# A change to a kernel

A Trainium2 kernel in Tile. Each change is traced through the code before it is run; then its result is given, and at the end why.

## The inputs

From the reference program:

~~~python
D_MODEL = 1024
BATCH = 1
SEQ = 512
DEPTH = 1
HEAD_DIM = 64
ROPE_DIM = HEAD_DIM // 4
ROPE_THETA = 500000.0
NORM_EPS = 1e-6
ATTN_SCALE = HEAD_DIM ** -0.5
NSA_HEADS = 8
NSA_GROUPS = 2
NSA_REP = NSA_HEADS // NSA_GROUPS
CMP_LEN = 32
CMP_STRIDE = 16
CMP_HIDDEN = 256
SEL_BLOCK = 64
SEL_TOPN = 8
WINDOW = 512
WIN_QBLOCK = 128
NSA_QCHUNK = 64
MOBA_HEADS = 8
MOBA_BLOCK = 256
MOBA_TOPK = 3
MOBA_QCHUNK = 16
PAD_MULT = 256
D_FF = ((-(-8 * D_MODEL // 3)) + 255) // 256 * 256
PLE_DIM = 256
IN_SPLITS = ((NSA_HEADS * HEAD_DIM,) + (NSA_GROUPS * HEAD_DIM,) * 6 + (3 * NSA_HEADS,)
             + (MOBA_HEADS * HEAD_DIM,) * 3 + (D_MODEL, D_MODEL))
IN_COLS = sum(IN_SPLITS)
IN_CUTS = tuple(int(c) for c in np.cumsum(IN_SPLITS)[:-1])
kernel_name = 'hybrid_nsa_moba_swiglu_ple'
_drawn_inputs = setup_inputs
def setup_inputs(seed: int = 0) -> dict:
    key = jax.random.key(seed)
    ks = jax.random.split(key, 25)
    def normal(k, shape, scale):
        return jax.random.normal(k, shape, jnp.float32) * scale
    def gain(k, n):
        return 1.0 + 0.1 * jax.random.normal(k, (DEPTH, n), jnp.float32)
    L, dh = DEPTH, HEAD_DIM
    nsa_w, moba_w = NSA_HEADS * dh, MOBA_HEADS * dh
    return {
        'x': normal(ks[0], (BATCH, SEQ, D_MODEL), 1.0),
        'p': normal(ks[1], (DEPTH, BATCH, SEQ, PLE_DIM), 1.0),
        'positions': jnp.tile(jnp.arange(SEQ, dtype=jnp.int32)[None, :], (BATCH, 1)),
        'g_mix': gain(ks[2], D_MODEL),
        'w_in': normal(ks[3], (L, D_MODEL, IN_COLS), D_MODEL ** -0.5),
        'nsa_q_gain': gain(ks[4], dh),
        'nsa_kc_gain': gain(ks[5], dh),
        'nsa_ks_gain': gain(ks[6], dh),
        'nsa_kw_gain': gain(ks[7], dh),
        'nsa_pe_k': normal(ks[8], (L, CMP_LEN, dh), 0.1),
        'nsa_pe_v': normal(ks[9], (L, CMP_LEN, dh), 0.1),
        'nsa_ck_w1': normal(ks[10], (L, CMP_LEN * dh, CMP_HIDDEN), (CMP_LEN * dh) ** -0.5),
        'nsa_ck_w2': normal(ks[11], (L, CMP_HIDDEN, dh), CMP_HIDDEN ** -0.5),
        'nsa_cv_w1': normal(ks[12], (L, CMP_LEN * dh, CMP_HIDDEN), (CMP_LEN * dh) ** -0.5),
        'nsa_cv_w2': normal(ks[13], (L, CMP_HIDDEN, dh), CMP_HIDDEN ** -0.5),
        'moba_q_gain': gain(ks[14], dh),
        'moba_k_gain': gain(ks[15], dh),
        'w_up_nsa': normal(ks[16], (L, nsa_w, D_MODEL), nsa_w ** -0.5),
        'w_up_moba': normal(ks[17], (L, moba_w, D_MODEL), moba_w ** -0.5),
        'w_out': normal(ks[18], (L, D_MODEL, D_MODEL), D_MODEL ** -0.5),
        'g_ffn': gain(ks[19], D_MODEL),
        'w_ffn_in': normal(ks[20], (L, D_MODEL, 2 * D_FF), D_MODEL ** -0.5),
        'w_ffn_out': normal(ks[21], (L, D_FF, D_MODEL), D_FF ** -0.5),
        'g_ple': gain(ks[22], D_MODEL),
        'w_ple_gate': normal(ks[23], (L, D_MODEL, D_MODEL), D_MODEL ** -0.5),
        'w_ple_proj': normal(ks[24], (L, PLE_DIM, D_MODEL), PLE_DIM ** -0.5),
    }
def setup_inputs(seed=0):
    import zlib
    import numpy as np
    out = dict(_drawn_inputs(seed))
    spreads = {}
    factors = {'nsa_q_gain': 7.878,
     'nsa_kc_gain': 8.0,
     'nsa_ks_gain': 8.0,
     'nsa_kw_gain': 8.0,
     'nsa_pe_k': 8.0,
     'nsa_pe_v': 4.021,
     'moba_q_gain': 7.311,
     'moba_k_gain': 7.804,
     'g_ple': 3.466}
    for name, (base, spread) in spreads.items():
        noise = np.random.default_rng([zlib.crc32(name.encode()), seed]).standard_normal(out[name].shape)
        drawn = base * np.exp(spread * noise) if base else spread * noise
        out[name] = __import__('jax').numpy.asarray(drawn.astype(out[name].dtype))
    for name, factor in factors.items():
        out[name] = (out[name] * factor).astype(out[name].dtype)
    return out
~~~

## The kernel

This version passes the check below. Parts that the changes do not touch are left out, as marked.

~~~python
from contextlib import ExitStack, nullcontext
import numpy as np
import concourse.bass as bass
import concourse.tile as tile
from concourse import mybir
from concourse._compat import with_exitstack
from concourse.masks import make_identity
F32 = mybir.dt.float32
F32R = mybir.dt.float32r
I32 = mybir.dt.int32
AF = mybir.ActivationFunctionType
OP = mybir.AluOpType
AX = mybir.AxisListType
PSUM = bass.MemoryType.PSUM
S = 512
D = 1024
KT = D // 128
QT = S // 128
DH = 64
DFF = 2816
NF = DFF // 128
PLAIN = 2
PHASE = 8
EPS = 1e-6
NCMP = 32
CH = 256
BIG = 1.0e30
WARM = 10
BIG_BUFS = 34
AHEAD = 7
FILL_RATE = (0.95, 0.65, 80)
BEFORE_UM = 3
BEGUN = 2
SCALE = "vvva"
OUT_ORDER = [[("11", 0), ("11", 1), ("t1", 0), ("t2", 0), ("t1", 1), ("t2", 1), ("21", 0), ("22", 0),
              ("t3", 0), ("t3", 1), ("21", 1), ("22", 1), ("t4", 0), ("t4", 1)],
             [("11", 0), ("t1", 0), ("21", 0), ("11", 1), ("t1", 1), ("t2", 0), ("t2", 1), ("21", 1),
              ("t3", 0), ("22", 0), ("22", 1), ("t3", 1), ("t4", 0), ("t4", 1)]]
TWO_SUMS = (3, 5, 7, 9, 11, 13, 15)
SEVEN = {"pg": ["11", "21", "t1", "t2", "t3", "22", "t4"],
         "wo": ["11", "t1", "t2", "21", "t3", "22", "t4"]}
INV_FREQ = [float.fromhex(v) for v in (
    "0x1.0000000000000p+0", "0x1.8d275e0000000p-3", "0x1.3411900000000p-5", "0x1.ddee9c0000000p-8",
    "0x1.72ba440000000p-10", "0x1.1f91f00000000p-12", "0x1.be21880000000p-15", "0x1.5a0f4e0000000p-17")]
def split_two_pi():
    from fractions import Fraction
    rest = Fraction(6283185307179586476925286766559, 10 ** 30)
    parts = []
    for _ in range(6):
        e = 0
        while rest * 2 ** e < 32:
            e += 1
        q = int(rest * 2 ** e)
        parts.append(float(Fraction(q, 2 ** e)))
        rest -= Fraction(q, 2 ** e)
    return parts
class Weights:
    def __init__(self, nc, pool, units):
        self.nc, self.pool, self.units = nc, pool, units
        self.raw, self.done, self.last, self.kept = {}, {}, None, {}
        self.n_raw = self.n_split = self.n_get = 0
        self.depth = 2
        self.between = self.more = None
    def load(self, upto):
        while self.n_raw < min(upto, len(self.units)):
            i = self.n_raw
            src, n, tag = self.units[i][1:]
            if tag != "wr" and self.more is None:
                return
            self.n_raw += 1
            if isinstance(src, str):
                continue
            pool, bufs = (self.pool if tag == "wr" else self.more), 3
            t = self.raw[i] = pool.tile([128, 1024], F32, name=f"wr{i}", tag=tag, bufs=bufs)
            if isinstance(src, tuple) and src[0] == "sum":
                src = self.added[src[0], src[1], src[3]][src[2]]
            if not isinstance(src, tuple) and len(src.shape) == 3:
                self.nc.sync.dma_start(t[:, :n].rearrange("p (q c) -> p q c", c=512), src.rearrange("q p c -> p q c"))
                continue
            if isinstance(src, tuple):
                for k, part in enumerate(src):
                    h = t[:, 512 * k:512 * k + 512]
                    if part is not None:
                        self.nc.sync.dma_start(h, self.added[part] if isinstance(part, tuple) else part)
                continue
            for a, b in self.pieces(i, n):
                (self.nc.sync if i else self.nc.scalar).dma_start(t[:, a:b], src[:, a:b])
    def pieces(self, i, n):
        return [(0, n // 2), (n // 2, n)] if i == 0 else [(0, n)]
    def halves(self, i, n):
        src = self.units[i][1]
        return [(0, 512), (512, 1024)] if isinstance(src, tuple) and src[0] != "sum" and n == 1024 else [(0, n)]
    def parts(self):
        i = self.n_split
        self.load(i + 1)
        self.n_split += 1
        key, src, n, tag = self.units[i]
        if isinstance(src, str):
            t, q = (self.kept[x] for x in src.split("+"))
            with self.tc.issue_after(self.low):
                self.nc.vector.tensor_add(t[:, :n], t[:, :n], q[:, :n])
        else:
            t = self.raw.pop(i)
        if key[0] == "fo" and not isinstance(src, str):
            self.kept[key[3]] = t
        if isinstance(src, tuple) and None in src:
            k = 512 * src.index(None)
            with self.tc.issue_after(self.low):
                self.nc.vector.tensor_add(t[:, k:k + 512], self.last[:, :512], self.last[:, 512:])
        self.last = t
        h = self.pool.tile([128, 1024], F32R, name=f"wh{i}", tag="wh", bufs=4)
        l = self.pool.tile([128, 1024], F32R, name=f"wl{i}", tag="wl", bufs=4)
        self.done[i] = (h, l)
        for a, b in self.pieces(i, n):
            for c, d in self.halves(i, n) if i else [(a, b)]:
                self.begun = self.nc.scalar.activation(h[:, c:d], t[:, c:d], AF.Copy).ins
            if i == a == 0:
                yield
            if self.between is not None and key[0] in ("ga", "um"):
                with self.tc.issue_after(self.between):
                    self.low = self.nc.gpsimd.tensor_tensor(l[:, a:b], t[:, a:b], h[:, a:b].bitcast(F32), op=OP.subtract).ins
            else:
                self.low = self.nc.vector.tensor_sub(l[:, a:b], t[:, a:b], h[:, a:b].bitcast(F32)).ins
            yield
    def split(self, upto):
        while self.n_split < min(upto, len(self.units)):
            run(self.parts())
    def ahead(self):
        self.split(self.n_get + 2)
    def get(self, key, more=True):
        i = self.n_get
        assert self.units[i][0] == key, (self.units[i][0], key)
        self.n_get += 1
        self.split(i + (self.depth if more else 1))
        self.load(i + AHEAD)
        return self.done.pop(i)
def run(gen):
    for _ in gen:
        pass
def weave(main, side, ratio=1.0, later=None, turn=0):
    acc, alive = 0.0, True
    for n, _ in enumerate(main):
        acc += ratio if later is None or n < turn else later
        while acc >= 1.0 and alive:
            acc -= 1.0
            try:
                next(side)
            except StopIteration:
                alive = False
# ... lines 150 to 152 left out
def delay(gen, n):
    for _ in range(n):
        yield
    yield from gen
def chain(*gens):
    for g in gens:
        yield from g
def ordered(pattern, **gens):
    for c in pattern:
        if c != ".":
            next(gens[c], None)
        yield
    for g in gens.values():
        run(g)
def steps(gen, n):
    for _ in range(n):
        next(gen, None)
class Slabs:
    def __init__(self, make, name, dt=F32R):
        self.make, self.name, self.dt, self.tiles = make, name, dt, {}
    def tile(self, i):
        if i not in self.tiles:
            self.tiles[i] = self.make(f"{self.name}{i}", self.dt)
        return self.tiles[i]
    def __getitem__(self, k):
        return self.tile(k // 2)[:, k % 2, :]
@with_exitstack
def hybrid_kernel(ctx: ExitStack, tc: tile.TileContext, a, out):
    nc = tc.nc
    cp = ctx.enter_context(tc.tile_pool(name="cp", bufs=1))
    big = ctx.enter_context(tc.tile_pool(name="big", bufs=BIG_BUFS))
    wp = ctx.enter_context(tc.tile_pool(name="wp", bufs=3))
    sp = ctx.enter_context(tc.tile_pool(name="sp", bufs=5))
    attention_only = ctx.enter_context(ExitStack())
    pp = attention_only.enter_context(tc.tile_pool(name="pp", bufs=3))
    ps = ctx.enter_context(tc.tile_pool(name="ps", bufs=1, space=PSUM))
    V, A, G, T = nc.vector, nc.scalar, nc.gpsimd, nc.tensor
    def t4(name, dt=F32R):
        return big.tile([128, 2, 512], dt, name=name, tag="t4")
    def flat(t):
        return t.rearrange("p a b -> p (a b)")
    def slabs(name, dt=F32R):
        return Slabs(t4, name, dt)
    def t2(name, dt=F32):
        return sp.tile([128, 512], dt, name=name, tag="t2")
    def t5(name, dt=F32):
        return pp.tile([128, 1280], dt, name=name, tag="t5")
    def bank(name, tag, dt=F32):
        return ps.tile([128, 512], dt, name=name, tag=tag, bufs=2)
    def four(name, tags):
        return [bank(f"{name}{t}", tags[t // 2]) for t in range(QT)]
    def small(name, shape, dt=F32, bufs=2):
        return sp.tile(shape, dt, name=name, tag=name.rstrip("0123456789_"), bufs=bufs)
    def mixed(*names):
        for i in range(4):
            for nm in names:
                yield (nm, i), a[nm][i], {"cb": 512, "cc": 560}.get(nm, 1024)
    units = [*mixed("qm")]
    units += [(("kvc", i), a["kvc"][i], 1024) for i in range(2)]
# ... lines 212 to 215 left out
    dram = ctx.enter_context(tc.tile_pool(name="dram", bufs=1, space=bass.MemoryType.DRAM))
    added = {}
    flat_ = lambda t: t.rearrange("m p k -> (m p k)")
    def adding_blocks(nm):
        w = a[nm]
        ts = {n: dram.tile([2, 128, 1024], F32, name=nm + n) for n in ("s1", "s3", "t2", "22")}
        for n, first, second in (("s1", w[1, 0], w[1, 1]), ("s3", w[1, 0], w[0, 0]), ("t2", ts["s1"], w[0, 0]),
                                 ("22", ts["t2"], w[0, 1])):
            added["sum", nm, n] = ts[n]
            G.dma_start(flat_(ts[n]), flat_(first), max_dma_last_dim=8192)
            yield
            G.dma_start(flat_(ts[n]), flat_(second), accum_op=OP.add, max_dma_last_dim=8192)
            yield
    def block_units(nm):
        direct = {"11": (0, 0), "21": (0, 1), "t4": (1, 1)}
        sums = {"t1": "s1", "t2": "t2", "t3": "s3", "22": "22"}
        for n, (name, p) in enumerate((name, p) for name in SEVEN[nm] for p in range(2)):
            src = a[nm][direct[name]][p] if name in direct else ("sum", nm, p, sums[name])
            yield (nm, name, p), src, 1024, "wx" if n % 2 else "wr"
    def adding(ph):
        def pair_of_sums(w, m, n, put):
            b = [[w[r, c, m:m + n] for c in range(2)] for r in range(2)]
            ts = [dram.tile([n, 128, w.shape[4]], F32, name=f"{w.tensor.name}{name}{m}") for name in ("s1", "s3")]
            for t, name in zip(ts, ("s1", "s3")):
                put(name, m, t)
                G.dma_start(flat_(t), flat_(b[1][0]), max_dma_last_dim=8192)
                yield
            for t, y in zip(ts, (b[1][1], b[0][0])):
                G.dma_start(flat_(t), flat_(y), accum_op=OP.add, max_dma_last_dim=8192)
                yield
        def put_fi(name, m, t):
            for i in range(t.shape[0]):
                added["fi", m + i, name] = t[i]
        def put_fo(name, m, t):
            added["sum", m // 4, name] = t
# ... lines 251 to 253 left out
    def adding_more(ph):
        m, n = 4 * ph, min(4, 11 - 4 * ph)
        ts = {k: dram.tile([n, 128, 512], F32, name=f"fo{k}{m}") for k in ("t2", "22")}
        for k, first, c in (("t2", added["sum", ph, "s1"], 0), ("22", ts["t2"], 1)):
            added["sum", ph, k] = ts[k]
            G.dma_start(flat_(ts[k]), flat_(first), max_dma_last_dim=8192)
            yield
            G.dma_start(flat_(ts[k]), flat_(a["fo"][0, c, m:m + n]), accum_op=OP.add, max_dma_last_dim=8192)
            yield
    def seven(key, w):
        n = ("fi", key[1] - PLAIN)
        a11, a12, a21, a22 = (w[r, c, n[1]] for r in range(2) for c in range(2))
        yield ((*key, 0), (a11, (*n, "s1")), 1024, "wr")
        yield ((*key, 1), (None, a12), 1024, "wx")
        yield ((*key, 2), ((*n, "s3"), None), 1024, "wr")
        yield ((*key, 3), a22, 512, "wx")
    def hidden_units(m0, m1):
        for m in range(m0, m1):
            if m < PLAIN:
                yield from (((("fi", m, i), a["fi"][2 * m + i], 1024)) for i in range(2))
            else:
                yield from seven(("fi", m), a["fi7"])
    def out_units(ph):
        for name, kp in OUT_ORDER[ph == 2]:
            pairs = slice(2 * kp, min(2 * kp + 2, (11 - 4 * ph)))
            n = 512 * (pairs.stop - pairs.start)
            w = lambda r, c: a["fo"][r, c, 4 * ph:][pairs]
            src = {"11": lambda: w(0, 0), "21": lambda: w(0, 1), "t4": lambda: w(1, 1),
                   "t1": lambda: ("sum", ph, pairs, "s1"), "t3": lambda: ("sum", ph, pairs, "s3"),
                   "t2": lambda: f"11{kp}+t1{kp}", "22": lambda: f"11{kp}+21{kp}"}[name]()
            if ph == 2 and name in ("t2", "22"):
                src = ("sum", ph, pairs, name)
            yield (("fo", ph, name, f"{name}{kp}"), src, n, "wx" if name == "11" or (ph, name, kp) in ((2, "21", 0), (2, "t2", 1), (2, "22", 1)) else "wr")
# ... lines 287 to 296 left out
    W = Weights(nc, wp, [u if len(u) == 4 else (*u, "wr") for u in units])
    W.added, W.tc = added, tc
    add = chain(adding_blocks("wo"), adding(0), adding(1), adding(2), adding_more(2), adding_blocks("pg"))
    W.load(1)
    warm = cp.tile([128, 1], F32, name="warm")
    V.memset(warm, 0.0)
    A.activation(warm, warm, AF.Sin)
    gv = cp.tile([128, 3, KT], F32, name="gv")
    xin = slabs("xin", F32)
    xh, xl = slabs("xh"), slabs("xl")
    def norm_split(src, gain, h, l):
        return (A.activation(h, src, AF.Copy, scale=gain).ins,
                V.scalar_tensor_tensor(l, src, gain, h.bitcast(F32), op0=OP.mult, op1=OP.subtract).ins)
    ones = cp.tile([128, 128], F32, name="ones")
# ... lines 311 to 320 left out
    pos_i = cp.tile([128, 5], I32, name="pos_i")
    nc.sync.dma_start(pos_i, a["pos"])
    first = W.parts()
    next(first)
    ahead = V.tensor_scalar(xh[0], xin[0], gv[:, 0, 0:1], None, op0=OP.mult).ins
    with tc.issue_after(ahead):
        next(first)
        low = V.scalar_tensor_tensor(xl[0], xin[0], gv[:, 0, 0:1], xh[0].bitcast(F32), op0=OP.mult, op1=OP.subtract).ins
    with tc.issue_after(low):
        next(first)
    for kt in range(1, KT):
        in_order = norm_split(xin[kt], gv[:, 0, kt:kt + 1], xh[kt], xl[kt])
    xn = [t4(f"xn{tt}", F32) for tt in range(QT)]
    sq = cp.tile([128, QT], F32, name="sq")
# ... lines 335 to 337 left out
    hg = cp.tile([128, 6, 16], F32, name="hg")
    nc.sync.dma_start(hg, a["hg"].rearrange("(o h) d -> o h d", o=1).broadcast_to([128, 6, 16]))
    kg = cp.tile([128, 6], F32, name="kg")
    nc.sync.dma_start(kg[0:64], a["hgT"])
    pe = cp.tile([128, 2, 2, 16], F32, name="pe")
    nc.sync.dma_start(pe, a["pe"])
    ident = cp.tile([128, 128], F32, name="ident")
    make_identity(nc, ident)
    identr = cp.tile([128, 128], F32R, name="identr")
    V.tensor_copy(identr, ident)
    half_neg = cp.tile([128, 32], F32, name="half_neg")
    V.memset(half_neg, -0.5)
    big_mask = pp.tile([128, 512], F32, name="big_mask", tag="big_mask", bufs=1)
# ... lines 351 to 353 left out
    cmp_one = cp.tile([128, 1, NCMP], F32, name="cmp_one")
    cmp_big = cp.tile([128, QT, NCMP], F32, name="cmp_big")
# ... lines 356 to 360 left out
    cs2 = cp.tile([128, 5, 16], F32, name="cs2")
    sn2 = cp.tile([128, 5, 16], F32, name="sn2")
# ... lines 363 to 386 left out
    def inverse_rms(sums, rn):
        V.tensor_scalar(rn, sums, 1.0 / D, EPS, op0=OP.mult, op1=OP.add)
        return G.tensor_tensor(rn, rn, half_neg[:, :rn.shape[1]], op=OP.pow).ins
    tables_after = []
    def rms_stats(name, sums):
        rn = cp.tile([128, QT], F32, name=name + "rn")
        tables_after.append(inverse_rms(sums, rn))
        rhn = cp.tile([128, QT], F32, name=name + "rh")
# ... lines 395 to 400 left out
        rb = pp.tile([128, 512], F32, name="rb", tag="rb", bufs=1)
        V.tensor_copy(rb, c)
        return rb, rn, rhn
    def natural(nm, n, banks):
        for u in range(4):
            wh, wl = W.get((nm, u))
            for tt in range(QT):
                sl = slice(tt * 128, (tt + 1) * 128)
# ... lines 409 to 418 left out
    def tmm(o, wh, wl, j, h, l, start, stop, skip=False):
        sl = slice(j * 128, (j + 1) * 128)
        with tc.issue_after(anchors[-1]) if anchors else nullcontext():
            T.matmul(o, wh[:, sl], h, start=start, stop=False, skip_group_check=skip)
            T.matmul(o, wh[:, sl], l, start=False, stop=False, skip_group_check=skip)
            return T.matmul(o, wl[:, sl], h, start=False, stop=stop, skip_group_check=skip).ins
    def ttile(key, o):
        wh, wl = W.get(key)
        for kt in range(KT):
            tmm(o, wh, wl, kt, xh[kt], xl[kt], kt == 0, kt == KT - 1)
            yield
    in_turn, squared, ropes = [], [], []
    def head_norm(srcs, nh, np_, groups, rn=None, tt0=0, tables=None, between=None):
# ... lines 432 to 459 left out
        def rope(g, t0):
# ... lines 461 to 470 left out
            if rn is not None:
                ropes.append(done)
                if len(ropes) > 4:
                    with tc.issue_after(done):
                        next(add)
        t0 = tt0
        rest = []
# ... lines 478 to 482 left out
    def split_turned(src, hl, gain):
        g = None if gain is None else gain[src[1]]
        x, hi, lo = src[0], hl[src[1]], hl[slice(64, 128) if src[1].start == 0 else slice(0, 64)]
        if g is None:
            A.activation(hi, x, AF.Copy)
            return V.tensor_sub(lo, x, hi.bitcast(F32)).ins
        A.activation(hi, x, AF.Copy, scale=g)
        return V.scalar_tensor_tensor(lo, x, g, hi.bitcast(F32), op0=OP.mult, op1=OP.subtract).ins
    def turned(parts, tag, dst, gain):
        b = bank("tb", tag)
        for t, x in enumerate(parts):
            T.transpose(b[:, tts(t)], x, ident)
        for i in range(2):
            half = slice(64 * i, 64 * i + 64)
            last = split_turned((b[half], half), dst[:, i], gain)
        return last
    swaps = {}
    def swap(src, name, queue):
        if name not in swaps:
            t = swaps[name] = t4("k2" + name)
            queue.dma_start(t[0:64].bitcast(F32), src[64:128].bitcast(F32))
            queue.dma_start(t[64:128].bitcast(F32), src[0:64].bitcast(F32))
    def put_v(src, rn, dst):
        v = src.rearrange("p (h d) -> p h d", d=DH)
        A.activation(dst[:, :, 0:DH], v, AF.Copy, scale=rn)
        V.scalar_tensor_tensor(dst[:, :, DH:128], v, rn, dst[:, :, 0:DH].bitcast(F32), op0=OP.mult, op1=OP.subtract)
    def norm_heads(nm, banks, tables, between=None):
        W.ahead()
        es = [t4(f"{nm}e{i}", F32) for i in range(2)]
        return es, head_norm(banks, 8, 128, es, rn0, 0, tables, between)
    def finish(rest):
        for f in rest:
            f()
            yield
    def heads(es, dst, tags, gain, after=None):
        for n in range(4):
            in_turn[:] = [turned([es[t // 2][:, t % 2, n * 128:(n + 1) * 128] for t in range(QT)],
                                 tags[n % len(tags)], dst.tile(n), gain)]
            if after:
                next(after)
            yield
    qm_b = four("qm", "ab")
    nat = natural("qm", 512, qm_b)
    steps(nat, 12)
    kgs = kg[0:64]
    for i, ks in ((0, (1, 2, 3)), (4, (5,))):
# ... lines 529 to 535 left out
    r20 = cp.tile([128, QT], F32, name="r20")
# ... lines 537 to 540 left out
    def gain_tables(i, t0=0, n=QT):
        c, s = (cp.tile([128, n, 16], F32, name=f"g{x}{i}") for x in "cs")
        for o, t, j in ((c, cs2, 0), (s[:, :, 0:8], sn2[:, :, 0:8], 8), (s[:, :, 8:16], sn2[:, :, 8:16], 0)):
            w = o.shape[2]
            with tc.issue_after(tables_after[0]):
                G.tensor_tensor(o, t[:, t0:t0 + n], hg[:, i, j:j + w].unsqueeze(1).to_broadcast([128, n, w]), op=OP.mult)
        tables[i] = c, s
    gain_tables(4)
    run(nat)
    QM, KM, QN = slabs("QM"), slabs("KM"), slabs("QN")
    XX = {}
    def in_order_of(f, *args, **kw):
        with tc.issue_after(in_turn[0]) if in_turn else nullcontext():
            in_turn[:] = [f(*args, **kw).ins]
# ... lines 555 to 583 left out
    QM, KM, QN = slabs("QM"), slabs("KM"), slabs("QN")
    ck, cv = compress_in(0, "k"), compress_in(1, "v")
    def keys_begun():
        steps(ck, KT + 1 + BEGUN)
        return in_turn[0]
    qm_t, rest = norm_heads("qm", qm_b, tables[4], keys_begun)
    for i in (5, 2, 0, 3):
        gain_tables(i)
    gain_tables(1, 4, 1)
    steps(ck, 4 - BEGUN)
    steps(cv, KT + 1)
    GT = slabs("GT", F32)
    def gates(i0, i1, tag="a"):
        for i in range(i0, i1):
            o = bank("ga", tag)
            yield from ttile(("ga", i), o)
            z = GT[i]
            V.tensor_tensor(z, o, rb0, op=OP.mult)
            A.activation(z, z, AF.Tanh)
    KN = [t4(f"KN{i}") for i in range(2)]
    VNt = [t4(f"VN{i}") for i in range(2)]
    VN = [flat(t).rearrange("p (k g d) -> p k g d", k=QT, g=2) for t in VNt]
    ginv = cp.tile([128, QT, 24], F32, name="ginv")
# ... lines 607 to 620 left out
        def rest():
            split = head_norm([raw[:, tt] for tt in range(QT)], 2, 128, [e], rn0, 0, tables[gi])[0]
            yield
            split()
            yield
            turned([e[:, tt] for tt in range(QT)], tag, KN[i], kg[:, gi:gi + 1])
            yield
        return rest()
    hid = {}
    def hidden(nm, tag):
        o = bank(nm + "hid", tag)
        for u in range(4):
            wh, wl = W.get((nm + "1", u))
            for j in range(4):
                x = XX[nm][(4 * u + j) // 8][:, (4 * u + j) % 8]
                T.matmul(o[:, :CH], x, wh[:, j * CH:(j + 1) * CH], start=u + j == 0, stop=False)
                T.matmul(o[:, :CH], x, wl[:, j * CH:(j + 1) * CH], start=False, stop=u * j == 9)
                if j % 2:
                    yield
        tmp = t2("ht")[0:64, :CH]
        A.activation(tmp, o[64:128, :CH], AF.Copy)
        z = small("hz_", [64, CH])
        V.tensor_tensor(z, o[0:64, :CH], tmp, op=OP.add)
        A.activation(tmp, z, AF.Tanh, scale=0.5)
        V.scalar_tensor_tensor(z, tmp, 1.0, z, op0=OP.add, op1=OP.mult)
        hid[nm] = z
    KC = cp.tile([128, 2, 64], F32R, name="KC")
    KCv = KC.rearrange("p g (e c) -> p g e c", e=2)
    VC = flat(t4("VC")).rearrange("p (h d) -> p h d", d=128)
    MI = flat(t4("MI"))
# ... lines 651 to 697 left out
    PC = {}
# ... lines 699 to 738 left out
    def beside(nat, ahead, after, side, wait):
        side = delay(side, wait)
        for u in range(4):
            steps(ahead, 2 + u // 3)
            for _ in range(4):
                next(nat)
                next(side, None)
            steps(after, 2)
        run(chain(nat, after))
        return side
# ... lines 749 to 751 left out
    km_t, rest = norm_heads("km", km_b, tables[5])
    next(cv)
    cb_b = four("cb", "ab")
    run(beside(natural("cb", 256, cb_b), chain(), chain(), (f() for f in rest[:1]), 5))
# ... lines 756 to 764 left out
    for i in range(2):
        swap(KM.tile(i), f"M{i}", nc.sync)
    kn = kv_chunk(cc_b, 1, 3, "a")
    side = ordered("khkhchch.c......kss.ss.ss.s.s.ss.s", c=cmp_kv(1, "v", "a"), h=qn_h, k=kn, s=cmp_scores())
    def finish_head(pv, h, dst, ybuf):
        tmp = t2("yt")
        A.activation(tmp[0:64], pv[64:128], AF.Copy)
        if h % 2 == 0:
            ybuf[0] = t2("yf")
        y = ybuf[0]
        V.tensor_tensor(y[64 * (h % 2):64 * (h % 2) + 64], pv[0:64], tmp[0:64], op=OP.add)
        if h % 2:
            A.activation(dst[0][h // 2], y, AF.Copy)
            V.tensor_sub(dst[1][h // 2], y, dst[0][h // 2].bitcast(F32))
    P_OFF = [0, 128, 384, 768]
    def attention(jobs):
# ... lines 781 to 830 left out
        def apply(job, st, kb):
            if job["first"] and kb == 0:
                pv[0] = bank("pv", "v")
            o = pv[0][:, kb * 128:]
            cols = slice(st["off", kb], st["off", kb] + S - kb * 128)
            T.matmul(o, job["v"](kb), st.pop(("ph", kb))[:, cols], start=job["first"] and kb == 0, stop=False)
            if kb == 2 and job["last"] and job["cmp"] is not None:
                vc, pc = job["cmp"][0], PC[job["cmp"][1]]
                T.matmul(pv[0], vc, pc[:, 0, :], start=False, stop=False)
                T.matmul(pv[0], vc, pc[:, 1, :], start=False, stop=False)
            T.matmul(o, job["v"](kb), st.pop(("pl", kb))[:, cols], start=False, stop=job["last"] and kb == 2)
        def last_apply(x):
            apply(*x, 2)
            if x[0]["last"]:
                finish_head(pv[0], x[0]["h"], x[0]["dst"], ybuf)
        for i in range(len(jobs) + 2):
# ... lines 847 to 871 left out
            if prev:
# ... lines 873 to 878 left out
                if i < len(jobs) - 1:
                    with tc.issue_after(seen):
                        next(add)
                apply(*prev, 1)
                apply(*prev, 3)
# ... lines 884 to 886 left out
    YM, YN = [slabs("YMh"), slabs("YMl")], [slabs("YNh"), slabs("YNl")]
    def k_of(src, name, j):
        return lambda: swap(src(), name, A), lambda: (src()[:, j, :], swaps[name][:, j, :])
    jobs = []
    for h in range(8):
        i, hh = divmod(h, 4)
        prep, k = k_of(lambda h=h: KM.tile(h // 2), f"M{h // 2}", h % 2)
# ... lines 894 to 902 left out
    def up(nm, Y, done):
        for i in range(4):
            wh, wl = W.get((nm, i))
            os = []
            for j in range(2):
                o = bank(nm + "o", "a")
                os.append(o)
                for kt in range(4):
                    tmm(o, wh, wl, j * 4 + kt, Y[0][kt], Y[1][kt], kt == 0, kt == 3)
                    yield
                done(2 * i + j, o)
    def up_moba_done(o, b):
        t = GT[8 + o]
        V.scalar_tensor_tensor(t, t, 1.0, b, op0=OP.add, op1=OP.mult)
    VMt = [[t4(f"VM{i}{k}") for k in range(2)] for i in range(2)]
    VM = [[flat(VMt[i][k]).rearrange("p (k h d) -> p k h d", k=2, d=128) for k in range(2)] for i in range(2)]
# ... lines 919 to 921 left out
    for n in range(16):
        next(nat)
        next(side, None)
        if n >= 12:
            tt = n - 12
# ... lines 927 to 930 left out
    W.depth = 3
    steps(fill, 4)
    steps(att, 1)
    steps(fill, 4)
    run(weave(weave(att, fill, *FILL_RATE), side, 0.25))
    W.depth = 2
    attention_only.close()
    hp = ctx.enter_context(tc.tile_pool(name="hp", bufs=1))
    W.more = ctx.enter_context(tc.tile_pool(name="wx", bufs=1))
    class TokensSeven:
        def __init__(self, nm, upper, lower, place):
            self.nm, self.upper, self.lower, self.place = nm, upper, lower, place
            self.x, self.sums, self.banks, self.copied = {}, {}, {}, ()
        def split(self, name, p, src):
            t = t4(f"{self.nm}{name}{p}")
            h, l = (t[:, i].rearrange("p (k c) -> p k c", k=2) for i in range(2))
            self.high = A.activation(h, src, AF.Copy).ins
            self.low = V.tensor_sub(l, src, h.bitcast(F32)).ins
            self.x[name, p] = h, l
# ... lines 950 to 968 left out
        def products(self, name, turns=None):
# ... lines 970 to 973 left out
            def one(p, r, cols):
                o = os[r][:, cols]
                for k in range(2):
                    h, l = (t[:, k, 128 * r:128 * r + 128] for t in self.x[name, p])
                    w1, w2 = (w[:, 512 * k:512 * k + 512][:, cols] for w in ws[p])
                    with tc.issue_after(anchors[-1]) if anchors else nullcontext():
                        T.matmul(o, h, w1, start=name in ("11", "t1", "21") and p == k == 0, stop=False,
                                 skip_group_check=True)
                        T.matmul(o, h, w2, start=False, stop=False, skip_group_check=True)
                        ins = T.matmul(o, l, w1, start=False, stop=True, skip_group_check=True).ins
                anchors.append(ins)
            if turns:
                ws += [W.get((self.nm, name, p), more=False) for p in range(2)]
                for r, cols in turns:
                    for p in range(2):
# ... lines 989 to 991 left out
            for p in range(2):
                ws.append(W.get((self.nm, name, p), more=False))
                for r in range(2):
                    one(p, r, slice(0, 512))
# ... lines 996 to 1004 left out
    M7 = TokensSeven("wo", [GT.tile(p) for p in range(2)], [GT.tile(2 + p) for p in range(2)],
                     {"11": "s", "t2": "s", "t3": "s", "t4": "s", "t1": "v", "22": "v", "21": "a"})
    def up_nsa_done(o, b):
        t = GT[o]
        ins = V.scalar_tensor_tensor(t, t, 1.0, b, op0=OP.add, op1=OP.mult).ins
        G.dma_start(t, GT[8 + o], accum_op=OP.add)
        return ins
    def mixed_block(ins, *blocks):
        with tc.issue_after(ins), tc.issue_after(W.begun):
            for name, p in blocks:
                M7.block(name, (p,))
# ... lines 1016 to 1018 left out
    def split_embedding():
        A.activation(PIh, pin, AF.Copy)
        V.tensor_sub(PIl, pin, PIh.bitcast(F32))
    kept = dram.tile([4, 128, 1024], F32, name="kept")
    def half(i):
        return slice(i * CH, (i + 1) * CH)
    def tts(t):
        return slice(t * 128, (t + 1) * 128)
    X = [[t4(f"X{r}{i}", F32) for i in range(2)] for r in range(2)]
    def tokens(tt, i):
        return X[tt % 2][i][:, tt // 2]
# ... lines 1030 to 1033 left out
    for i in range(4):
        wh, wl = W.get(("un", i))
        os = [bank("uno", "ab"[j]) for j in range(2)]
        for kts in ((range(3), range(3, 4)) if i == 0 else (range(4),)):
# ... lines 1038 to 1049 left out
    def square_sums(name):
        parts = cp.tile([128, 2, QT], F32, name=name + "sq")
        total = cp.tile([128, QT], F32, name=name + "rn")
        def add(tt, i):
            return A.activation(t2("sqx"), tokens(tt, i), AF.Square, accum_out=parts[:, i, tt:tt + 1]).ins
        def inverse(t0, t1):
            r = total[:, t0:t1]
            V.tensor_add(r, parts[:, 0, t0:t1], parts[:, 1, t0:t1])
            inverse_rms(r, r)
            return r
        return add, inverse
    add_square, inverse_1 = square_sums("st1")
    Y = [None] * QT
    parts = {}
    def residual(name, r, o):
        tt, i, f = {"11": (r, 0, 0.5), "t1": (2 + r, 1, -0.5), "t2": (2 + r, 0, 0.5), "21": (r, 0, 0.5),
                    "t3": (2 + r, 1, -0.5), "22": (2 + r, 0, 0.5), "t4": (r, 1, -0.5)}[name]
        t = tokens(tt, i)
        if name in ("11", "t1", "t2"):
            if r == 0:
                parts[name] = t4(f"wo{name}c", F32)
            M7.copied = (A.activation(parts[name][:, r], o, AF.Copy, scale=f).ins,)
            G.dma_start(t, parts[name][:, r], accum_op=OP.add)
        else:
            V.scalar_tensor_tensor(t, o, f, t, op0=OP.mult, op1=OP.add)
            M7.squared = add_square(tt, i)
    def normed(hf):
        r = inverse_1(2 * hf, 2 * hf + 2)
        for tt in range(2 * hf, 2 * hf + 2):
            Y[tt] = t4(f"Y{tt}", F32)
        for i in range(2):
            for k in range(2):
                y, x = Y[2 * hf + k][:, i], tokens(2 * hf + k, i)
                if i:
                    M7.scaled = V.tensor_scalar(y, x, r[:, k:k + 1], None, op0=OP.mult).ins
                else:
                    A.activation(y, x, AF.Copy, scale=r[:, k:k + 1])
    xh, xl = slabs("x2h"), slabs("x2l")
    XF = [t4(f"XF{j}", F32) for j in range(4)]
    highs, lows, left = [], [], []
    def turned_half(hf):
# ... lines 1091 to 1098 left out
        def leave(j):
            for k in range(2):
                gain, x = gv[:, 1, 2 * j + k:2 * j + k + 1], XF[j][:, k, half(hf)]
                if k == 0:
                    left.append(A.activation(x, bs[j][:, half(k)], AF.Copy, scale=gain).ins)
                else:
                    left.append(V.tensor_scalar(x, bs[j][:, half(k)], gain, None, op0=OP.mult).ins)
        def split(j):
            x, h, l = (t[:, :, half(hf)] for t in (XF[j], xh.tile(j), xl.tile(j)))
            highs.append(A.activation(h, x, AF.Copy).ins)
            lows.append(V.tensor_sub(l, x, h.bitcast(F32)).ins)
        before = left[:]
        def ordered_leave(j):
            with ExitStack() as order:
                for x in before:
                    order.enter_context(tc.issue_after(x))
                leave(j)
# ... lines 1116 to 1121 left out
    def embedding():
        ws = [W.get(("pj", kt), more=False) for kt in range(2)]
        PP = slabs("PP", F32)
        for n in range(8):
# ... lines 1126 to 1135 left out
            if c:
                A.dma_start(kept[tt], flat(PP.tile(tt)))
# ... lines 1138 to 1141 left out
    def next_block(at):
        with tc.issue_after(W.begun), tc.issue_after(W.low), tc.issue_after(M7.low):
            for name, p in beside_.get(at, ()):
                with tc.issue_after(M7.low) if name == "t2" else nullcontext():
                    M7.block(name, (p,))
                if (name, p) == ("t2", 1):
                    M7.copied += (M7.high,)
                elif (name, p) == ("t3", 0):
                    parts["t3"] = M7.low
        if at == ("21", 0):
            M7.copied += (parts["t3"],)
# ... lines 1153 to 1163 left out
    other = embedding()
    steps(other, 2)
    first_half = turned_half(1)
    with tc.issue_after(first_half):
        steps(other, 3)
    with tc.issue_after(M7.scaled), tc.issue_after(M7.squared):
        W.split(W.n_get + 1)
# ... lines 1171 to 1175 left out
        def __init__(self, name):
            self.name, self.at = name, {}
        def sums(self, b11, b12, b21, b22, t1, t2, t4):
            V.tensor_sub(t1, b11, b12)
            V.tensor_sub(b12, b22, b12)
            V.scalar_tensor_tensor(t2, t1, -1.0, b22, op0=OP.mult, op1=OP.subtract)
            V.scalar_tensor_tensor(t4, t2, -1.0, b21, op0=OP.mult, op1=OP.subtract)
# ... lines 1183 to 1199 left out
    def seven(key, blocks):
        banks = [bank("sa", "a"), bank("sb", "b"), bank("sc", "s")]
        for u, hf, t, k, first, last in ((0, 0, "11", 0, True, False), (0, 1, "t1", 2, True, False),
# ... lines 1203 to 1205 left out
            if hf == 0:
                wh, wl = W.get((*key, u), more=False)
            o = banks[k][:, :CH]
            for j in range(4):
# ... lines 1210 to 1214 left out
    def hidden_plain(m, out):
        bg, bu = bank("fg", "a"), bank("fu", "b")
        w = [W.get(("fi", m, i)) for i in range(2)]
        for b, (wh, wl) in zip((bg, bu), w):
            for cols in (half(1), half(0)) if m == 0 and b is bg else (slice(0, 512),):
                for kt in range(KT):
                    ins = tmm(b[:, cols], wh, wl, kt, xh[kt][:, cols], xl[kt][:, cols], kt == 0, kt == KT - 1)
                if m == 0:
                    anchors.append(ins)
        zg = t2("zg")
        A.activation(zg, bg, AF.Silu)
        V.tensor_tensor(out, bu, zg, op=OP.mult)
    def hidden_seven(m, out):
        g, u = t2("zg"), t2("u")
        lo, hi, v, u = g[:, half(0)], g[:, half(1)], u[:, half(1)], u[:, half(0)]
        for t, o in seven(("fi", m), XB):
# ... lines 1231 to 1234 left out
            elif t == "t2":
                turned(A.activation(hi, o, AF.Copy).ins, m % PHASE == 0)
            elif t == "21":
                V.tensor_add(lo, lo, o)
            elif t == "t3":
                turned(A.activation(v, o, AF.Copy, scale=-1.0).ins)
                V.tensor_add(u, u, v)
            elif t == "22":
                V.tensor_add(hi, hi, o)
                A.activation(g, g, AF.Silu)
                multiplied.append(HI.tensor_tensor(out[:, half(1)], hi, u, op=OP.mult).ins)
            else:
                V.scalar_tensor_tensor(out[:, half(0)], o, -1.0, lo, op0=OP.mult, op1=OP.mult)
    XB = Blocks("xb")
    HB = [Blocks(f"h{ph}") for ph in range(3)]
    HI = G
    waiting, multiplied = [], []
    def turned(after, now=True):
        if waiting and now:
            with tc.issue_after(after):
                waiting.pop()()
    first_of_pair = None
    def summed_blocks(j):
        x, y = flat(XF[j]), flat(Y[j])
        b11, b12, b21, b22 = (x[:, half(i)] for i in range(4))
        t1, t2_, t3, t4_ = (y[:, half(i)] for i in range(4))
        with ExitStack() as order:
            for low in lows[-4:]:
                order.enter_context(tc.issue_after(low))
            V.tensor_sub(t1, b11, b12)
            V.tensor_sub(t3, b22, b12)
        V.scalar_tensor_tensor(t2_, t1, -1.0, b22, op0=OP.mult, op1=OP.subtract)
        V.scalar_tensor_tensor(t4_, t2_, -1.0, b21, op0=OP.mult, op1=OP.subtract)
        XB.split(j, (y, ("t1", "t2", "t3", "t4")))
        for name, kt, hf in (("11", 2 * j, 0), ("21", 2 * j + 1, 0), ("22", 2 * j + 1, 1)):
            XB.at[j, name] = xh[kt][:, half(hf)], xl[kt][:, half(hf)]
    def hidden(m):
        nonlocal first_of_pair
        make = hidden_plain if m < PLAIN else hidden_seven
        ph, (j, odd) = m // PHASE, divmod(m % PHASE, 2)
        if not odd:
            first_of_pair = hp.tile([128, 512], F32, name="hf")
            make(m, first_of_pair)
        else:
            f, g = first_of_pair, hp.tile([128, 5 * CH], F32, name="hg")
            make(m, g[:, :512])
            b = [g[:, half(i)] for i in range(5)]
            HB[ph].sums(f[:, half(0)], f[:, half(1)], b[0], b[1], b[2], b[3], b[4])
            parts = [(g[:, :1024], ("21", "22", "t1", "t2")), (f, ("11", "t3")), (b[4], ("t4",))]
            if m + 1 == NF:
                parts[:2] = parts[1::-1]
            turn = lambda: HB[ph].split(j, *parts)
            if m + 1 < PLAIN:
                turn()
            else:
                waiting.append(turn)
    def into(name, r, o):
        x11, x12, x21, x22 = X[r][0][:, 0], X[r][0][:, 1], X[r][1][:, 0], X[r][1][:, 1]
        to, op = {"11": (x11, OP.add), "t1": (x22, OP.subtract), "t2": (x12, OP.add), "21": (x11, OP.add),
                  "t3": (x22, OP.subtract), "22": (x12, OP.add), "t4": (x21, OP.subtract)}[name]
        if name == "11":
            c = t2("fc")
            A.activation(c, o, AF.Copy)
            o = c
        return V.tensor_tensor(to, to, o, op=op).ins
    def ffn_out(ph, between={}):
        groups = [[0, 1], [2, 3] if ph < 2 else [2]]
        place = {"11": "v", "t2": "v", "t3": "v", "t4": "v", "21": "b", "t1": "s", "22": "s"}
        banks = {}
        for name, kp in OUT_ORDER[ph == 2]:
            tag = place[name]
            if tag not in banks:
                banks[tag] = [bank(f"s{tag}{r}", tag) for r in range(2)]
            between.get((name, kp), lambda: None)()
            wh, wl = W.get(("fo", ph, name, f"{name}{kp}"), more=False)
            if ph == 2 and name == "t1":
                turned(W.begun)
            for r, o in enumerate(banks[tag]):
                for q, j in enumerate(groups[kp]):
                    h, l = (t[:, 128 * r:128 * r + 128] for t in HB[ph].at[j, name])
                    w1, w2 = (t[:, 512 * q:512 * q + 512] for t in (wh, wl))
                    with tc.issue_after(anchors[-1]):
                        T.matmul(o, h, w1, start=name in ("11", "t1", "21") and kp == q == 0, stop=False,
                                 skip_group_check=True)
                        T.matmul(o, h, w2, start=False, stop=False, skip_group_check=True)
                        ins = T.matmul(o, l, w1, start=False, stop=True, skip_group_check=True).ins
                anchors.append(ins)
                late = ph == 2 and (name, kp) == ("t3", 1)
                if r == 0 and not late:
                    W.split(W.n_get + 2)
                if kp == 1:
                    ins = into(name, r, o)
                if r == 1 and late:
                    with tc.issue_after(ins):
                        W.split(W.n_get + 2)
    m = 0
    for ph in range(2):
        n = PHASE * (ph + 1) + 1
        for m in range(m, n):
            hidden(m)
            if m == 0:
                for j in range(4):
                    summed_blocks(j)
            elif m >= PLAIN:
                with tc.issue_after(multiplied[-1]):
                    steps(add, 2 if m in TWO_SUMS else 1)
        ffn_out(ph)
        m = n
    for m in range(m, NF):
        hidden(m)
    PP = slabs("PQ", F32)
    add_square, inverse_2 = square_sums("st2")
    upper, lower = [], []
    P7 = TokensSeven("pg", upper, lower, {"11": "s", "t2": "s", "t3": "s", "t4": "s", "21": "b", "t1": "v", "22": "v"})
    def gain_in(o, b, kt):
        g = gv[:, 2, kt:kt + 1]
        A.activation(o, b, AF.Copy, scale=g)
    def turned_upper():
        for p in range(2):
            upper.append(t4(f"x3u{p}", F32))
            for k in range(2):
                kt = 2 * p + k
                b = bank("fob", "ab"[p])
                for tt in range(QT):
                    T.transpose(b[:, tts((tt + 2) % QT)], tokens(tt, 0)[:, tts(kt)], ident)
                gain_in(upper[p][:, k], b, kt)
            P7.block("11", (p,))
    def turned_lower(hf):
        for p in range(2):
            if hf == 0:
                lower.append(t4(f"x3l{p}", F32))
            b = bank("fob", "a")
            with tc.issue_after(anchors[-1]):
                for k in range(2):
                    for r in range(2):
                        ins = T.transpose(b[:, 256 * k + 128 * r:256 * k + 128 * r + 128],
                                          tokens(2 - 2 * hf + r, 1)[:, tts(2 * p + k)], ident).ins
            for k in range(2):
                gain_in(lower[p][:, k, half(hf)], b[:, half(k)], 4 + 2 * p + k)
        anchors.append(ins)
    ffn_out(2, {("t3", 1): turned_upper, ("t4", 1): lambda: (turned_lower(0), P7.block("21"))})
    rh2 = cp.tile([128, 2, QT], F32, name="st2rh")
    first_parts = {}
    def gated(tt, c, z, x, cols, sign, by_transfer=False):
        at = slice(512 * c + cols.start, 512 * c + cols.stop)
        A.activation(z, x, AF.Tanh, scale=rh2[:, sign, tt:tt + 1])
        V.scalar_tensor_tensor(z, z, 1.0, PP[2 * tt + c][:, cols], op0=OP.add, op1=OP.mult)
        if by_transfer:
            G.dma_start(tokens(tt, c), z, accum_op=OP.add)
            G.dma_start(out[tt][:, at], tokens(tt, c))
            return
        V.tensor_tensor(z, z, tokens(tt, c)[:, cols], op=OP.add)
        nc.sync.dma_start(out[tt][:, at], z)
    def ended(name, r, o, cols):
        if name in ("11", "t1", "t2"):
            if r == 0:
                first_parts[name] = t4(f"pg{name}c", F32)
            ins = A.activation(first_parts[name][:, r], o, AF.Copy).ins
            if name == "t2":
                P7.copied = (ins,)
        elif name == "t4":
            if name not in first_parts:
                first_parts[name] = t4("pgz", F32)
            gated(2 + r, 1, first_parts[name][:, r, cols], o[:, cols], cols, 1)
        else:
            first, tt, c, sign = {"21": ("11", 2 + r, 0, 0), "t3": ("t1", r, 1, 1), "22": ("t2", r, 0, 0)}[name]
            z = first_parts[first][:, r]
            V.tensor_add(z, z, o)
            gated(tt, c, z, z, cols, sign, name != "22")
    def embedded(hf):
        for i in range(2 * hf, 2 * hf + 2):
            nc.sync.dma_start(flat(PP.tile(i)), kept[i])
    def squares(*at):
        with tc.issue_after(W.begun), tc.issue_after(P7.high):
            for tt, i in at:
                add_square(tt, i)
    def scales(hf):
        with tc.issue_after(P7.low):
            r = inverse_2(2 * hf, 2 * hf + 2)
            for i, f in enumerate((0.5, -0.5)):
                V.tensor_scalar(rh2[:, i, 2 * hf:2 * hf + 2], r, f, None, op0=OP.mult)
    def beside_first():
        turned_lower(1)
        P7.block("t1")
        embedded(1)
    def normed(hf):
        squares(*((2 * hf + r, i) for i in range(2) for r in range(2)))
        scales(hf)
    def last_split():
        with tc.issue_after(P7.copied[0]):
            P7.block("t4")
    beside_ = {("11", 0): beside_first, ("11", 1): lambda: normed(1), ("21", 0): lambda: P7.block("t2"),
               ("21", 1): lambda: (normed(0), embedded(0)),
               ("t1", 0): lambda: P7.block("t3"), ("t2", 0): lambda: P7.block("22"),
               ("t3", 0): last_split}
    for name in SEVEN["pg"]:
        for e in P7.products(name, ((1, half(0)), (0, slice(0, 512)), (1, half(1))) if name == "t4" else None):
            if e is None:
                beside_.get((name, 0), lambda: None)()
            else:
                ended(name, *e)
        beside_.get((name, 1), lambda: None)()
def layout(i):
    f = lambda t: np.ascontiguousarray(t)
    c = f
    def nat(w):
        n = w.shape[1]
        return f(w.reshape(4, 2, 128, n).transpose(0, 2, 1, 3).reshape(4, 128, 2 * n))
    def nat2(w):
        return f(np.concatenate([nat(w[:, c:c + 512]) for c in (0, 512)]))
    def tra(w):
        k, m = w.shape
        return f(w.reshape(k // 128, 128, m // 128, 128).transpose(2, 1, 0, 3).reshape(m // 128, 128, k))
    def grp(t, n):
        m, p, k = t.shape
        return f(t.reshape(m // n, n, p, k).transpose(0, 2, 1, 3).reshape(m // n, p, n * k))
    def quarters(t):
        k = t.shape[-1] // 256
        t = t.reshape(*t.shape[:-1], k, 2, 128)
        return f(np.moveaxis(t, -2, -4).reshape(*t.shape[:-4], 2, 128, k * 128))
# ... lines 1455 to 1460 left out
    pos5 = np.concatenate([pos.reshape(QT, 128).T, np.tile(pos[cend], 4)[:, None]], axis=1)
    hg = np.concatenate([i[n] for n in ("nsa_q_gain", "nsa_kc_gain", "nsa_ks_gain", "nsa_kw_gain",
                                        "moba_q_gain", "moba_k_gain")], axis=0)
    def pet(p):
        t = p[0].reshape(16, 2, DH).transpose(2, 1, 0)
        return np.concatenate([t, t], axis=0)
# ... lines 1467 to 1495 left out
def kernel(**inputs):
    import concourse.bacc as bacc
    from concourse.bass_utils import run_bass_kernel_spmd
    arrays = layout({k: np.asarray(v) for k, v in inputs.items()})
    nc = bacc.Bacc("TRN2", target_bir_lowering=False, num_devices=1, dynamic_dma_scratch_size=1024)
    args = {k: nc.dram_tensor(k, v.shape, mybir.dt.from_np(v.dtype), kind="ExternalInput").ap()
            for k, v in arrays.items()}
    out = nc.dram_tensor("out", (QT, 128, D), F32, kind="ExternalOutput").ap()
    with tile.TileContext(nc, schedule_with_timeline_sim=True) as tc:
        hybrid_kernel(tc, args, out)
    r = run_bass_kernel_spmd(nc, [arrays], core_ids=[0])
    return r.results[0]["out"].reshape(1, S, D)
~~~

## The check

Each version is built for the chip and then run in the instruction-level simulator with its race detector on. The run must end, and the outputs must be finite and agree with the reference within bounds. A version can fail by a data race, a semaphore race, a deadlock, NaN or inf, wrong values, a read of memory that it has not written, or a refusal by the build. The simulator fills memory that was never written with NaN and refuses most reads of bytes that still belong to an earlier tile. Tile gives a tile its slot at its first write; tiles of one tag take their slots in the order in which the code first writes them, while other ready work may be reordered; a deadlock over slots is found when the kernel is built.

## Change 1, to the kernel above

~~~diff
--- before.py
+++ after.py
@@ -26,7 +26,7 @@
 CH = 256
 BIG = 1.0e30
 WARM = 10
-BIG_BUFS = 34
+BIG_BUFS = 35
 AHEAD = 7
 FILL_RATE = (0.95, 0.65, 80)
 BEFORE_UM = 3
~~~

### Trace

1. The diff has one hunk. `BIG_BUFS = 34` becomes 35. It feeds only `tc.tile_pool(name="big", bufs=BIG_BUFS)`, where tag `"t4"` takes tiles `[128, 2, 512]`. No PSUM bank, index, shape, dtype or DRAM tile changes.

2. Size of the new slot. 2 × 512 × 4 B = 4096 B per partition, in F32 and F32R alike. The tag goes from 34 × 4096 = 139264 B to 35 × 4096 = 143360 B.

3. Does the extra slot break ordering or slot waits? Tiles of one tag take slots in first-write order, and a wait for a release can only be met sooner with one more slot. Tile tracks reuse of each slot. With 35 slots more t4 tiles may be live at once, which calls for no new increment or read. A deadlock or a stale read does not follow from this. Timing may move, but the `issue_after` edges keep their instructions. What remains is space.

4. Which limit applies? The Trainium skill's SBUF page gives 224 KiB active per partition on trn2, that is 229376 B, less the DMA-descriptor scratch. The kernel sets `dynamic_dma_scratch_size=1024`, so about 228352 B is left rather than 208 KiB.

5. Pool `wp`: `wr` 3 × 4096 = 12288, `wh` 4 × 4096 = 16384, `wl` 4 × 4096 = 16384. Sum 45056 B.

6. Pool `sp`, `bufs=5`: `t2` is `[128, 512]`, 5 × 2048 = 10240 B. Does `small("hz_", [64, CH])` take two slots or five? Its parameter `bufs=2` is not handed on: the body is `sp.tile(shape, dt, name=name, tag=...)`, so the pool's five apply. 64 partitions still reserve the bytes on all 128, giving 5 × 1024 = 5120 B. Sum 15360 B, with no other `small` tag counted.

7. Pool `pp`, `bufs=3`: `t5` 3 × 1280 × 4 = 15360 B, `big_mask` 2048 B and `rb` 2048 B with `bufs=1`. Sum 19456 B. It closes at `attention_only.close()`. After that come `hp` (`hf` 2048 and `hg` 5 × 256 × 4 = 5120) and `wx` (3 × 4096 = 12288), which is 7168 + 12288 = 19456 B. The two phases have the same size, so neither leaves room for the slot.

8. Pool `cp`, printed tiles only, padded to 32 B:
   - `warm` 32, `gv` 96, `ones` 512, `pos_i` 32, `sq` 32: 704.
   - `hg` 384, `kg` 32, `pe` 256, `ident` 512, `identr` 512, `half_neg` 128: 1824, running 2528.
   - `cmp_one` 128, `cmp_big` 512, `cs2` 320, `sn2` 320: 1280, running 3808.
   - one set of `rms_stats` tiles, 32 + 32, and `r20` 32: 96, running 3904.
   - `gain_tables` for 4, 5, 2, 0, 3: five times 2 × 256 = 2560, and for 1 with n = 1: 2 × 64 = 128. Running 6592.
   - `ginv` 4 × 24 × 4 = 384, `KC` 512: running 7488.
   - `st1sq`, `st1rn`, `st2sq`, `st2rn`, `st2rh`, 32 each: 160, running 7648 B.

9. Sum with 34 slots: 139264 + 45056 + 15360 + 19456 + 7648 = 226784 B. That is 1568 B under 228352, which agrees with the passing code and leaves 1568 B for the unseen tiles. With 35 slots it is 230880 B. That is 2528 B above 228352 and 1504 B above the full 229376 B, even if the scratch were free.

10. Could an early-phase tile be absent at the peak? `cp`, `big`, `wp` and `sp` are entered on `ctx` and stay open to the end. Only `pp` is closed, and its replacement is equal in size. The left-out lines (`compress_in`, `score`, `rope_tables` and others) can only add tiles to these pools, not remove any. The one soft figure is the five slots of `hz`. At two slots the 35-slot sum would be 230880 − 3072 = 227808 B, only 544 B under the limit before any unseen tile. The printed `small` does not pass `bufs`, so five stands.

11. PSUM is unchanged: tags such as `a`, `b`, `s` and `v` with `bufs=2` at one bank each. The change adds no operand or instruction, so no engine or dtype rule is touched.

12. Weighing: data flow and ordering give no fault. The space total passes the partition's capacity by at least 1504 B on printed tiles alone, and the allocation is made while the kernel is built, before anything runs. The forecast is that the build refuses the kernel for lack of SBUF. The remaining doubt is how the builder reserves slots for small tags.

Verdict before the run: the build refuses it (chance of passing: 5 in 100).

### Result

The version was refused by the build.

~~~text
ValueError: Not enough space for pool "pp" with 19 kb per partition, max_allocated=0 in MemoryType.SB. There was 16.90625 kb per partition left
  Pool allocated at kernel.py:187
  line 1505, in kernel: hybrid_kernel(tc, args, out)
~~~

## Trying a fix

Steps 9 and 12 found the lack of space: with `BIG_BUFS = 35`, pool `pp` needs 19 KiB (19456 B) and 16.90625 KiB (17312 B) is left. A repair must free 2144 B outside `pp`, since `hp` and `wx` later need as much; one `wr` slot gives 4096 B.

~~~diff
--- before.py
+++ after.py
@@ -71,5 +71,5 @@
             if isinstance(src, str):
                 continue
-            pool, bufs = (self.pool if tag == "wr" else self.more), 3
+            pool, bufs = (self.pool, 2) if tag == "wr" else (self.more, 3)
             t = self.raw[i] = pool.tile([128, 1024], F32, name=f"wr{i}", tag=tag, bufs=bufs)
             if isinstance(src, tuple) and src[0] == "sum":
~~~

Two `wr` slots leave 17312 + 4096 = 21408 B for the 19456 B of `pp`, and again for `hp` with `wx`. The new risk is a slot deadlock. Each raw tile of tag `wr` is last read at its own split or, for `last` and `kept`, at a split that comes before the second next `wr` tile's split, so two slots suffice. Loads already run ahead of free slots. Left-out units are the remaining doubt. Chance of passing: 85 in 100.

The patched version passed the check.

The run confirms that two `wr` slots make room and build without a slot deadlock; the patched version was not run on a chip. The patch cures the fault for the check, keeps `BIG_BUFS = 35` and gives up one `wr` slot of read-ahead. "A repair must free 2144 B outside `pp`" is too strict: one slot less of `t5` together with one less of `wx` would also fit by the sizes, untried.

## Why change 1 failed

The rule is that all pools open together must fit one SBUF partition. The code supplies the sizes. `cp`, `big`, `wp` and `sp` are entered before `pp` and stay open, so each 4096 B slot of tag `t4` comes out of what is left for `pp`. Before the change 21408 B were left for it and 1952 B were spare, less than half a slot; that margin alone protected these lines.

On a chip. The build refuses this version, so no program exists and nothing reaches a chip.

The trace in hindsight. Steps 2, 4 and 7 hold and carry the forecast; its total does not.

Step 6 is false where it says of `bufs=2` "is not handed on". The printed body of `small` ends in `bufs=bufs`, so `hz_` takes two slots, 2048 B, and the printed part of `sp` is 12288 B. Step 10 repeats the slip in "so five stands".

Step 9 is therefore 3072 B too high in both sums. The printed tiles come to 223712 B with 34 slots and 227808 B with 35, which is 544 B under step 4's 228352 B. Step 12's "at least 1504 B on printed tiles alone" falls with it. The try leaned on steps 9 and 12, whose conclusion was right and whose sums were not.

With step 4's limit, the shortfall of 2144 B means at most 2688 B of unprinted tiles. The printed tiles alone do not decide the refusal; the unprinted ones carry it over the limit.

To carry over. When a change raises the slot count of a pool with large tiles, multiply the added slots by the bytes per partition and add up every pool open at the same time. Read each helper to its last argument before counting its slots, and when the margin is under one slot, allow for the tiles that are not in view.
